# A change to a kernel

A Trainium2 kernel in Tile for eight cores. Each change is traced through the code before it is run; then its result is given, and at the end why.

## The inputs

From the reference program:

~~~python
D_MODEL = 1024
BATCH = 1
SEQ = 1024
DEPTH = 1
CHUNK = 64
N_MEM = 256
MEM_HEADS = 4
MEM_HEAD_DIM = D_MODEL // MEM_HEADS
MIX_WIDTH = D_MODEL
HG_WIDTH = MIX_WIDTH // 2
HG_HEADS = 4
HG_HEAD_DIM = HG_WIDTH // HG_HEADS
SB_WIDTH = MIX_WIDTH - HG_WIDTH
SB_HEADS = 8
SB_HEAD_DIM = SB_WIDTH // SB_HEADS
SB_BLOCK = 128
D_FF = 2816
IN_COLS = 4 * HG_WIDTH + 3 * SB_WIDTH
EPS = 1e-6
kernel_name = "hybrid_hgrn2_stickbreaking_macaron_layer"
_drawn_inputs = setup_float32
def setup_float32(seed: int = 0) -> dict:
    key = jax.random.key(0)
    ks = jax.random.split(key, 24)
    f32 = jnp.float32
    def w(k, shape, fan_in, gain=1.0):
        return (jax.random.normal(k, shape, f32) * (gain * fan_in ** -0.5)).astype(f32)
    def norm_gain(k, shape):
        return (1.0 + 0.02 * jax.random.normal(k, shape, f32)).astype(f32)
    return {
        "x": jax.random.normal(ks[0], (BATCH, SEQ, D_MODEL), f32),
        "mem": jax.random.normal(ks[1], (BATCH, N_MEM, D_MODEL), f32),
        "ffn1_norm": norm_gain(ks[2], (DEPTH, D_MODEL)),
        "ffn1_w_gu": w(ks[3], (DEPTH, D_MODEL, 2 * D_FF), D_MODEL),
        "ffn1_w_down": w(ks[4], (DEPTH, D_FF, D_MODEL), D_FF),
        "mix_norm": norm_gain(ks[5], (DEPTH, D_MODEL)),
        "w_in": w(ks[6], (DEPTH, D_MODEL, IN_COLS), D_MODEL),
        "hg_lb_raw": (0.5 * jax.random.normal(ks[7], (DEPTH + 1, HG_WIDTH), f32)).astype(f32),
        "hg_gnorm": norm_gain(ks[8], (DEPTH, HG_WIDTH)),
        "sb_gnorm": norm_gain(ks[9], (DEPTH, SB_WIDTH)),
        "w_out": w(ks[10], (DEPTH, MIX_WIDTH, D_MODEL), MIX_WIDTH),
        "mem_q_norm": norm_gain(ks[11], (DEPTH, D_MODEL)),
        "mem_kv_norm": norm_gain(ks[12], (DEPTH, D_MODEL)),
        "mem_w_q": w(ks[13], (DEPTH, D_MODEL, D_MODEL), D_MODEL),
        "mem_w_kv": w(ks[14], (DEPTH, D_MODEL, 2 * D_MODEL), D_MODEL),
        "mem_w_o": w(ks[15], (DEPTH, D_MODEL, D_MODEL), D_MODEL),
        "ffn2_norm": norm_gain(ks[16], (DEPTH, D_MODEL)),
        "ffn2_w_gu": w(ks[17], (DEPTH, D_MODEL, 2 * D_FF), D_MODEL),
        "ffn2_w_down": w(ks[18], (DEPTH, D_FF, D_MODEL), D_FF),
        "final_norm": norm_gain(ks[19], (D_MODEL,)),
    }
def setup_float32(seed=0):
    import zlib
    import numpy as np
    out = dict(_drawn_inputs(seed))
    spreads = {}
    factors = {'ffn1_norm': 5.357,
     'mix_norm': 2.816,
     'hg_gnorm': 8.0,
     'sb_gnorm': 14.311,
     'mem_q_norm': 8.0,
     'mem_kv_norm': 8.0,
     'ffn2_norm': 8.0,
     'final_norm': 8.052}
    for name, (base, spread) in spreads.items():
        noise = np.random.default_rng([zlib.crc32(name.encode()), seed]).standard_normal(out[name].shape)
        drawn = base * np.exp(spread * noise) if base else spread * noise
        out[name] = __import__('jax').numpy.asarray(drawn.astype(out[name].dtype))
    for name, factor in factors.items():
        out[name] = (out[name] * factor).astype(out[name].dtype)
    return out
def setup_inputs():
    return {k: jnp.asarray(v).astype(jnp.bfloat16) for k, v in setup_float32(0).items()}
~~~

## The kernel

This version passes the check below. Parts that the changes do not touch are left out, as marked.

~~~python
from concourse import mybir
import concourse.bass as bass
from concourse.masks import make_identity
BF = mybir.dt.bfloat16
F32 = mybir.dt.float32
H = mybir.dt.float16
A = mybir.ActivationFunctionType
ALU = mybir.AluOpType
AX = mybir.AxisListType
ET = mybir.EngineType
ALL = [list(range(8))]
EPS = 1e-6
RC = 63488
R2 = RC + 15872
R3 = R2 + 49152
E0 = 33792
# ... lines 17 to 19 left out
def kernel(tc, ins, outs):
    nc = tc.nc
    with (
        tc.sbuf_pool(name="P", bufs=1) as P,
        tc.sbuf_pool(name="R", bufs=1) as R,
# ... lines 25 to 31 stand in the diff
    V, S, G, T = nc.vector, nc.scalar, nc.gpsimd, nc.tensor
    pid = nc.sync.partition_id()
    flight = []
    def rt(shape, dt, off, name):
        return R.tile(shape, dt, name=name, offset=off)
    def mm():
        return PSM.tile([128, 512], F32, name="mm")
    def acc():
        return PSA.tile([128, 512], F32, name="acc")
    def trp(dt=H):
        return PST.tile([128, 8, 128], dt, name="tr")
    def load(o, i):
        ins_ = nc.sync.dma_start(out=o, in_=i)
        if len(flight) >= IN_FLIGHT:
            tc.add_manual_dep(ins_.ins, flight[-IN_FLIGHT].ins.name,
# ... lines 47 to 50 left out
    def copy(eng, o, i):
        if eng is S:
            S.activation(o, i, A.Copy)
        else:
            eng.tensor_copy(o, i)
    def bc(ap, n):
        return ap.unsqueeze(2).to_broadcast([ap.shape[0], ap.shape[1], n])
    def mid_bc(ap, n, m):
        return ap.unsqueeze(1).to_broadcast([ap.shape[0], n, m])
    def bcast(cc, dst, src, sem, kind="rearrange", pattern="R p S f -> S p R f"):
        cc.remote_dma_broadcast_einops(dst[:], src[:], remote_sem=sem, **{kind: pattern})
    r1 = rt([128, 8, 256], H, RC, "r1")
    r2 = rt([128, 8, 96], H, RC + 4096, "r2")
    qT = rt([64, 8, 128], H, RC + 5632, "qT")
    kT = rt([64, 8, 128], H, RC + 7680, "kT")
    vr = rt([128, 8, 64], H, RC + 9728, "vr")
    fr = rt([128, 8, 128], H, RC + 10752, "fr")
    qr = rt([128, 8, 128], H, RC + 12800, "qr")
    ir = rt([128, 8, 64], H, RC + 14848, "ir")
# ... lines 70 to 76 stand in the diff
    wg1h = wg1[:].bitcast(H)
    wgv = ins["ffn1_w_gu"][0].rearrange("(k p) (two c) -> p k two c", p=128, two=2)
# ... lines 79 to 84 stand in the diff
            load(wg1[:, ks, 256 * two:256 * two + 256], wgv[:, ks, two, bass.ds(pid * 256, 256)])
    for t in range(1, 8):
        load(xs[t][:], x3[t])
    for two in range(2):
# ... lines 89 to 94 stand in the diff
    V.tensor_copy(ident_h[:], ident[:])
    onesf = P.tile([128, 128], F32, name="onesf")
    V.memset(onesf[:], 1.0)
# ... lines 98 to 101 left out
    def pow_rstd(dst):
        V.tensor_scalar(dst, dst, 1.0 / 1024, EPS, op0=ALU.mult, op1=ALU.add)
        G.tensor_tensor(dst, dst, mhalf[:, 0:dst.shape[1]], op=ALU.pow)
    vps = trp(BF)
    T.transpose(vps[:, 0, 0:8], vrow[0:8, :], ident[0:8, 0:8])
# ... lines 107 to 123 stand in the diff
            xt = rt([128, 8, 128], BF, 16384 + 2048 * t, f"xT{t}")
            ps = trp(BF)
            for k in range(8):
                T.transpose(ps[:, k, :], xs[t][:, k * 128:(k + 1) * 128], ident[:])
            copy(V, xt[:], ps[:])
            xT.append(xt)
        def gate_up(t, a, c0, w):
            ps = mm()
            for k in range(8):
                T.matmul(ps[:, 0:2 * w], xT[t][:, k, :], wg1h[:, k, c0:c0 + 2 * w], start=(k == 0), stop=(k == 7))
            so = (t % 2) * 256
            S.activation(sil[:, so:so + w], ps[:, 0:w], A.Silu, scale=ss1[:, t:t + 1])
# ... lines 136 to 180 stand in the diff
        mT = rt([128, 8, 256], H, 53760, "mT")
        wd1 = []
        wdv = ins["ffn1_w_down"][0].rearrange("(n two p) c -> n p two c", p=128, two=2)
        for n in range(11):
            w = rt([128, 2, 1024], BF, R2 + 4096 * n, f"wd1_{n}")
# ... lines 186 to 188 left out
            if n == 1:
# ... lines 190 to 192 left out
                wkvv = ins["mem_w_kv"][0].rearrange("(k p) (two c) -> p k two c", p=128, two=2)
                for two in range(2):
                    load(wkv[:, :, two, :], wkvv[:, :, two, bass.ds(pid * 128, 128)])
            if n == 8:
                xown = P.tile([128, 1024], BF, name="xr0")
# ... lines 198 to 220 stand in the diff
            T.matmul(ps[:, 0:256], wkv[:, k, 0, :], mT[:, k, :], start=(k == 0), stop=(k == 7))
        S.activation(kvs[:, 0:256], ps[:, 0:256], A.Copy)
        for n in range(2):
            ps = mm()
# ... lines 225 to 230 stand in the diff
        r2f = r2[:].rearrange("p r f -> p (r f)")
        def transposes(dst, src, c0, n, eng):
            ps = trp()
# ... lines 234 to 256 stand in the diff
                pow_rstd(dst)
# ... lines 258 to 304 stand in the diff
                V.tensor_tensor(d4[:, :, hh, :], psv[p0], mid_bc(rbf[p0], 4, 128), op=ALU.mult)
        def proj_N(n, dst):
            ps = mm()
# ... lines 308 to 318 stand in the diff
        V.tensor_tensor(lbw[:, 0:1], vt[:, 44:45], vt[:, 45:46], op=ALU.subtract)
        V.tensor_scalar(lbw[:, 1:2], lbw[:, 0:1], 40.0, -40.0, op0=ALU.min, op1=ALU.max)
        e = rt([128, 1024], F32, 18432, "e")
        L1 = rt([128, 1024], F32, 22528, "L1")
        L2 = rt([128, 1024], F32, 26624, "L2")
        B = rt([128, 1024], F32, 30720, "B")
        S.activation(lbw[:, 2:3], lbw[:, 1:2], A.Exp)
        S.activation(lbw[:, 3:4], lbw[:, 2:3], A.Ln, bias=1.0)
        V.tensor_tensor(lbw[:, 4:5], lbw[:, 1:2], lbw[:, 3:4], op=ALU.subtract)
        S.activation(lbw[:, 5:6], lbw[:, 4:5], A.Exp)
        frf = fr[:].rearrange("p r t -> p (r t)")
        qrf = qr[:].rearrange("p r t -> p (r t)")
        V.tensor_scalar(frf, frf, -1.0, 44.0, op0=ALU.mult, op1=ALU.min)
# ... lines 332 to 373 stand in the diff
        load(ghg[:], ins["hg_gnorm"][0].partition_broadcast(128))
        wout = rt([128, 8, 1024], BF, R2, "wout")
        wmq = rt([128, 8, 1024], BF, R2 + 16384, "wmq")
        wmo = rt([128, 8, 1024], BF, R2 + 32768, "wmo")
        for w, n in ((wout, "w_out"), (wmq, "mem_w_q"), (wmo, "mem_w_o")):
# ... lines 379 to 383 left out
        def load_wg2(b):
            w = rt([128, 2, 8, 352], BF, R3 + 11264 * b if b < 5 else 11264 * (b - 5), f"wg2_{b}")
            for two in range(2):
                for kh in range(2):
                    load(w[:, two, 4 * kh:4 * kh + 4, :], wg2v[:, 4 * kh:4 * kh + 4, two, b, :])
# ... lines 389 to 395 stand in the diff
        off.append(off[-1])
        sp = rt([128, 4608], H, 0, "sp")
        sw = rt([128, 4608], H, 9216, "sw")
        qTn = rt([64, 1024], H, 32768, "qTn")
        qTf = qT[:].rearrange("p r t -> p (r t)")
        S.preload_act_table_set("softplus")
        pieces = []
# ... lines 403 to 409 left out
        for j, c, w in pieces:
            ps = mm()
            o = off[j] + c
            T.matmul(ps[:, 0:w], kT[:, j, :], qTf[:, j * 128 + c:j * 128 + c + w], start=True, stop=(c > 0),
                     skip_group_check=True)
            if c == 0:
                T.matmul(ps[:, 0:128], ident[:], mneg[:], start=False, stop=True, skip_group_check=True)
            S.activation(sp[:, o:o + w], ps[:, 0:w], A.Softplus, scale=0.125)
            lo = max(c, 128)
            if lo < c + w:
                V.tensor_tensor(sp[:, off[j] + lo:o + w], sp[:, off[j] + lo:o + w],
# ... lines 421 to 455 stand in the diff
            for cc_ in range(4):
                c = 4 * g + cc_
                for i in range(4):
                    n = 32 * (i + 1)
                    T.matmul(psv[0:n, cc_, 32 * i:32 * i + 32],
# ... lines 461 to 478 stand in the diff
                     skip_group_check=True)
            if c == 0:
                T.matmul(ps[:, 0:128], ident[:], mpos[:], start=False, stop=False, skip_group_check=True)
            lo = max(c, 128)
            if lo < c + w:
                T.matmul(ps[:, lo - c:w], mstr[:], sp[:, off[j + 1] + lo - 128:off[j + 1] + c + w - 128],
# ... lines 485 to 497 stand in the diff
    for b in range(5, 8):
# ... lines 499 to 512 stand in the diff
    hst = P.tile([128, 12], F32, name="hst")
    def head_norm(src, nh, hd, c0, dst):
        f = src[:].rearrange("p r v -> p (r v)")
        V.tensor_tensor(sqh[:], f, f, op=ALU.mult)
        st = hst[:, c0:c0 + nh]
        V.tensor_reduce(st, sqh[:].rearrange("p (h d) -> p h d", h=nh), AX.X, ALU.add)
        S.activation(st, st, A.Ln, scale=1.0 / hd, bias=epst[:])
# ... lines 520 to 562 stand in the diff
            for dc in range(2):
                r_ = (2 * g + hh) * 2 + dc
                T.matmul(psv[:, hh, :], q2T[:, r_, :], kva[:, r_, 0:256], start=(dc == 0), stop=(dc == 1))
        mx = mst[:, 2 * g:2 * g + 2]
        V.tensor_reduce(mx, psv, AX.X, ALU.max)
        V.tensor_scalar(mx, mx, rs3[:], -1.0, op0=ALU.mult, op1=ALU.mult)
        for hh in range(2):
# ... lines 570 to 585 stand in the diff
            r_ = 4 * g + r4
            for n in range(2):
# ... lines 588 to 639 stand in the diff
~~~

## The check

Each version is built for the chip and then run in the instruction-level simulator with its race detector on. The run must end, and the outputs must be finite and agree with the reference within bounds. A version can fail by a data race, a semaphore race, a deadlock, NaN or inf, wrong values, a read of memory that it has not written, or a refusal by the build. The simulator fills memory that was never written with NaN and refuses most reads of bytes that still belong to an earlier tile. Tile gives a tile its slot at its first write; tiles of one tag take their slots in the order in which the code first writes them, while other ready work may be reordered; a deadlock over slots is found when the kernel is built.

## Change 1, to the kernel above

~~~diff
--- before.py
+++ after.py
@@ -25,7 +25,7 @@
         tc.psum_pool(name="PSA", bufs=2) as PSA,
         tc.psum_pool(name="PSM", bufs=4) as PSM,
         tc.psum_pool(name="PST", bufs=2) as PST,
-        tc.manual_schedule(engines={ET.Pool, ET.SP, ET.Activation}),
+        tc.manual_schedule(engines={ET.Pool, ET.SP, ET.Activation, ET.DVE, ET.PE}),
     ):
         body(tc, nc, ins, outs[0], P, R, PSA, PSM, PST)
 def body(tc, nc, ins, out, P, R, PSA, PSM, PST):
@@ -70,7 +70,6 @@
     kva = P.tile([128, 8, 512], H, name="kva")
     osr = P.tile([128, 8, 64], H, name="osr")
     ohr = P.tile([128, 8, 64], H, name="ohr")
-    S.preload_act_table_set("silu_and_others")
     x3 = ins["x"][0].rearrange("(t p) c -> t p c", p=128)
     xs = [rt([128, 1024], BF, 2048 * t, f"x{t}") for t in range(8)]
     wg1 = rt([128, 8, 704], BF, 32768, "wg1")
@@ -79,6 +78,11 @@
     vrow = P.tile([46, 128], BF, name="vrow")
     load(xs[0][:], x3[0])
     S.dma_start(out=vrow[0:8, :], in_=ins["ffn1_norm"][0].rearrange("(k p) -> k p", p=128))
+    S.preload_act_table_set("silu_and_others")
+    for i, n in enumerate(("mix_norm", "mem_q_norm", "mem_kv_norm", "ffn2_norm")):
+        S.dma_start(out=vrow[8 * i + 8:8 * i + 16, :], in_=ins[n][0].rearrange("(k p) -> k p", p=128))
+    S.dma_start(out=vrow[40:44, :], in_=ins["sb_gnorm"][0].rearrange("(k p) -> k p", p=128))
+    S.dma_start(out=vrow[44:46, :], in_=ins["hg_lb_raw"][:, :])
     for kh in range(2):
         ks = slice(4 * kh, 4 * kh + 4)
         for two in range(2):
@@ -89,6 +93,13 @@
         load(wg1[:, :, 512 + 96 * two:608 + 96 * two], wgv[:, :, two, bass.ds(pid * 96 + 2048, 96)])
     zer = P.tile([128, 128], BF, name="zer")
     V.memset(zer[:], 0.0)
+    warm = P.tile([128, 512], BF, name="hT")
+    V.memset(warm[:], 0.0)
+    def keep_warm(n):
+        ps = acc()
+        for _ in range(n):
+            T.matmul(ps[:], zer[:], warm[:], start=True, stop=True)
+    keep_warm(10)
     ident = P.tile([128, 128], BF, name="ident")
     make_identity(nc, ident[:])
     ident_h = P.tile([128, 128], H, name="ident_h")
@@ -107,17 +118,15 @@
     vt0 = P.tile([128, 8], F32, name="vt0")
     V.tensor_copy(vt0[:], vps[:, 0, 0:8])
     cc1 = tc.collective(replica_groups=ALL,
-                        shared_outs=[t[:] for t in (r1, r2, kva, fr, qT, kT, vr, qr, ir, ohr, osr)], sems=8)
+                        shared_outs=[t[:] for t in (r1, r2, kva, fr, qT, kT, vr, qr, ir, ohr, osr)], sems=9)
     with cc1 as cc:
-        s_r1, s_r2, s_kv, s_f, s_sb, s_qi, s_oh, s_os = cc.sems
+        s_r1, s_r2, s_kv, s_f, s_sb, s_q, s_iv, s_oh, s_os = cc.sems
         ss1 = P.tile([128, 8], F32, name="ss1")
         sqj = P.tile([128, 1024], BF, name="sqj")
         a1 = rt([128, 8, 256], H, 44032, "a1")
         a2 = rt([128, 8, 96], H, 48128, "a2")
         sil = P.tile([128, 512], H, name="sil")
         xT = []
-        for k in range(8):
-            V.tensor_scalar(wg1h[:, k, 0:512], wg1[:, k, 0:512], vt0[:, k:k + 1], None, op0=ALU.mult)
         def prep(t):
             S.activation(sqj[:], xs[t][:], A.Square, accum_out=ss1[:, t:t + 1])
             pow_rstd(ss1[:, t:t + 1])
@@ -136,45 +145,11 @@
             V.scalar_tensor_tensor(a[:, t, :], ps[:, w:2 * w], ss1[:, t:t + 1], sil[:, so:so + w],
                                    op0=ALU.mult, op1=ALU.mult)
         prep(0)
+        for k in range(4):
+            V.tensor_scalar(wg1h[:, k, 0:512], wg1[:, k, 0:512], vt0[:, k:k + 1], None, op0=ALU.mult)
         prep(1)
-        for t in range(8):
-            if t + 2 < 8:
-                prep(t + 2)
-            gate_up(t, a1, 0, 256)
-        bcast(cc, r1, a1, s_r1)
-        for i, n in enumerate(("mix_norm", "mem_q_norm", "mem_kv_norm", "ffn2_norm")):
-            S.dma_start(out=vrow[8 * i + 8:8 * i + 16, :], in_=ins[n][0].rearrange("(k p) -> k p", p=128))
-        S.dma_start(out=vrow[40:44, :], in_=ins["sb_gnorm"][0].rearrange("(k p) -> k p", p=128))
-        S.dma_start(out=vrow[44:46, :], in_=ins["hg_lb_raw"][:, :])
-        for k in range(8):
-            V.tensor_scalar(wg1h[:, k, 512:704], wg1[:, k, 512:704], vt0[:, k:k + 1], None, op0=ALU.mult)
-        for t in range(8):
-            gate_up(t, a2, 512, 96)
-        bcast(cc, r2, a2, s_r2)
-        trii = P.tile([128, 128], H, name="trii")
-        G.memset(trii[:], 1.0)
-        G.affine_select(out=trii[:], in_=trii[:], compare_op=ALU.is_ge, fill=0.0, base=0,
-                        pattern=[[-1, 128]], channel_multiplier=1)
-        mstr = P.tile([128, 128], H, name="mstr")
-        G.memset(mstr[:], 1.0)
-        G.affine_select(out=mstr[:], in_=mstr[:], compare_op=ALU.is_gt, fill=0.0, base=0,
-                        pattern=[[1, 128]], channel_multiplier=-1)
-        mincl = P.tile([128, 128], H, name="mincl")
-        G.memset(mincl[:], 1.0)
-        G.affine_select(out=mincl[:], in_=mincl[:], compare_op=ALU.is_ge, fill=0.0, base=0,
-                        pattern=[[1, 128]], channel_multiplier=-1)
-        mneg = P.tile([128, 128], BF, name="mneg")
-        G.memset(mneg[:], 0.0)
-        G.affine_select(out=mneg[:], in_=mneg[:], compare_op=ALU.is_gt, fill=-1e6, base=0,
-                        pattern=[[1, 128]], channel_multiplier=-1)
-        mpos = P.tile([128, 128], BF, name="mpos")
-        G.memset(mpos[:], 0.0)
-        G.affine_select(out=mpos[:], in_=mpos[:], compare_op=ALU.is_gt, fill=1e6, base=0,
-                        pattern=[[1, 128]], channel_multiplier=-1)
-        vps = trp(BF)
-        T.transpose(vps[:, 0, 0:46], vrow[:, :], ident[0:46, 0:46])
-        vt = P.tile([128, 46], F32, name="vt")
-        V.tensor_copy(vt[:], vps[:, 0, 0:46])
+        for k in range(4, 8):
+            V.tensor_scalar(wg1h[:, k, 0:512], wg1[:, k, 0:512], vt0[:, k:k + 1], None, op0=ALU.mult)
         wkv = rt([128, 8, 2, 128], BF, R3 + 49152, "wkv")
         mem = rt([128, 2, 1024], BF, 49664, "mem")
         memh = mem[:].bitcast(H)
@@ -198,23 +173,60 @@
                 load(xown[:], ins["x"][0][bass.ds(pid * 128, 128), :])
         winv = ins["w_in"][0].rearrange("(k p) c -> p k c", p=128)
         wg_in = {}
-        for i, (n, c0) in enumerate((("f", 512), ("sq", 2048), ("sk", 2560), ("sv", 3072), ("q", 0), ("i", 1024), ("g", 1536))):
+        for i, (n, c0) in enumerate((("f", 512), ("sq", 2048), ("sk", 2560), ("q", 0), ("i", 1024), ("sv", 3072), ("g", 1536))):
             w = rt([128, 8, 512], BF, R3 + 8192 * i, f"win_{n}")
             for half in range(4):
                 ks = slice(2 * half, 2 * half + 2)
                 load(w[:, ks, :], winv[:, ks, c0:c0 + 512])
             wg_in[n] = w
         ssm = P.tile([128, 2], F32, name="ssm")
-        for t in range(2):
-            S.activation(sqj[:], mem[:, t, :], A.Square, accum_out=ssm[:, t:t + 1])
-        S.preload_act_table_set("natural_log_exp_and_others")
-        pow_rstd(ssm[:])
-        for t in range(2):
+        for t in range(8):
+            if t + 2 < 8:
+                prep(t + 2)
+            gate_up(t, a1, 0, 256)
+            if t == 4:
+                trii = P.tile([128, 128], H, name="trii")
+                G.memset(trii[:], 1.0)
+                G.affine_select(out=trii[:], in_=trii[:], compare_op=ALU.is_ge, fill=0.0, base=0,
+                                pattern=[[-1, 128]], channel_multiplier=1)
+                mstr = P.tile([128, 128], H, name="mstr")
+                G.memset(mstr[:], 1.0)
+                G.affine_select(out=mstr[:], in_=mstr[:], compare_op=ALU.is_gt, fill=0.0, base=0,
+                                pattern=[[1, 128]], channel_multiplier=-1)
+                mincl = P.tile([128, 128], H, name="mincl")
+                G.memset(mincl[:], 1.0)
+                G.affine_select(out=mincl[:], in_=mincl[:], compare_op=ALU.is_ge, fill=0.0, base=0,
+                                pattern=[[1, 128]], channel_multiplier=-1)
+                mneg = P.tile([128, 128], BF, name="mneg")
+                G.memset(mneg[:], 0.0)
+                G.affine_select(out=mneg[:], in_=mneg[:], compare_op=ALU.is_gt, fill=-1e6, base=0,
+                                pattern=[[1, 128]], channel_multiplier=-1)
+                mpos = P.tile([128, 128], BF, name="mpos")
+                G.memset(mpos[:], 0.0)
+                G.affine_select(out=mpos[:], in_=mpos[:], compare_op=ALU.is_gt, fill=1e6, base=0,
+                                pattern=[[1, 128]], channel_multiplier=-1)
+                vps = trp(BF)
+                T.transpose(vps[:, 0, 0:46], vrow[:, :], ident[0:46, 0:46])
+                vt = P.tile([128, 46], F32, name="vt")
+                V.tensor_copy(vt[:], vps[:, 0, 0:46])
+            if t == 5:
+                for k in range(8):
+                    V.tensor_scalar(wg1h[:, k, 512:704], wg1[:, k, 512:704], vt0[:, k:k + 1], None, op0=ALU.mult)
+            if t == 6:
+                for m in range(2):
+                    S.activation(sqj[:], mem[:, m, :], A.Square, accum_out=ssm[:, m:m + 1])
+                pow_rstd(ssm[:])
+        bcast(cc, r1, a1, s_r1)
+        def mem_T(t):
             V.tensor_scalar(memh[:, t, :], mem[:, t, :], ssm[:, t:t + 1], None, op0=ALU.mult)
             ps = trp()
             for k in range(8):
                 T.transpose(ps[:, k, :], memh[:, t, k * 128:(k + 1) * 128], ident_h[:])
             V.tensor_tensor(mT[:, :, t * 128:(t + 1) * 128], ps[:], bc(vt[:, 24:32], 128), op=ALU.mult)
+        for t in range(3):
+            gate_up(t, a2, 512, 96)
+            if t < 2:
+                mem_T(t)
         kvs = P.tile([128, 512], H, name="kvs")
         ps = mm()
         for k in range(8):
@@ -225,6 +237,10 @@
             for k in range(8):
                 T.matmul(ps[:, 0:128], mT[:, k, n * 128:(n + 1) * 128], wkv[:, k, 1, :], start=(k == 0), stop=(k == 7))
             S.activation(kvs[:, 256 + n * 128:384 + n * 128], ps[:, 0:128], A.Copy)
+        for t in range(3, 8):
+            gate_up(t, a2, 512, 96)
+        S.preload_act_table_set("natural_log_exp_and_others")
+        bcast(cc, r2, a2, s_r2)
         bcast(cc, kva, kvs, s_kv, "repeat", "R p f -> S p R f")
         aT = rt([128, 22, 128], H, 57856, "aT")
         r1f = r1[:].rearrange("p r f -> p (r f)")
@@ -234,23 +250,25 @@
             for c in range(n):
                 T.transpose(ps[:, c, :], src[:, c * 128:(c + 1) * 128], ident_h[:])
             copy(eng, dst[:, c0:c0 + n, :], ps[:, 0:n, :])
+        y0, y1 = acc(), acc()
+        def down(y, h, lo, hi):
+            for c in range(lo, hi):
+                T.matmul(y[:], aT[:, c, :], wd1[c // 2][:, c % 2, h * 512:(h + 1) * 512],
+                         start=(c == 0), stop=(c == 21))
         cc.wait_inc(s_r1, 16, acquire=[r1[:]])
         transposes(aT, r1f[:, 0:1024], 0, 8, V)
         transposes(aT, r1f[:, 1024:2048], 8, 8, S)
+        for h, y in ((0, y0), (1, y1)):
+            down(y, h, 0, 16)
         cc.wait_inc(s_r2, 16, acquire=[r2[:]])
         transposes(aT, r2f[:, :], 16, 6, V)
-        y0, y1 = acc(), acc()
-        for lo, hi in ((0, 16), (16, 22)):
-            for h, y in ((0, y0), (1, y1)):
-                for c in range(lo, hi):
-                    T.matmul(y[:], aT[:, c, :], wd1[c // 2][:, c % 2, h * 512:(h + 1) * 512],
-                             start=(c == 0), stop=(c == 21))
+        for h, y in ((0, y0), (1, y1)):
+            down(y, h, 16, 22)
         ssr = P.tile([128, 16], F32, name="ssr")
-        def finish_residual(y0, y1, scale, xin, xout, col):
-            for h, y in ((0, y0), (1, y1)):
-                sl = slice(h * 512, (h + 1) * 512)
-                V.scalar_tensor_tensor(xout[:, sl], y[:], scale, xin[:, sl], op0=ALU.mult, op1=ALU.add)
-                S.activation(sqj[:, sl], xout[:, sl], A.Square, accum_out=ssr[:, col + h:col + h + 1])
+        def residual(h, y, scale, xin, xout, col):
+            sl = slice(h * 512, (h + 1) * 512)
+            V.scalar_tensor_tensor(xout[:, sl], y[:], scale, xin[:, sl], op0=ALU.mult, op1=ALU.add)
+            S.activation(sqj[:, sl], xout[:, sl], A.Square, accum_out=ssr[:, col + h:col + h + 1])
         def rstd_of(dst, col, pool):
             V.tensor_tensor(dst, ssr[:, col:col + 1], ssr[:, col + 1:col + 2], op=ALU.add)
             if pool:
@@ -258,47 +276,46 @@
             else:
                 S.activation(dst, dst, A.Ln, scale=1.0 / 1024, bias=epst[:])
                 S.activation(dst, dst, A.Exp, scale=-0.5)
-        def normT(xb, g0):
+        def residual_T(y0, y1, scale, xin, xout, col, g0):
             hT = P.tile([128, 8, 128], H, name="hT")
-            for h in range(2):
+            for h, y in ((0, y0), (1, y1)):
+                residual(h, y, scale, xin, xout, col)
                 ps = trp()
                 for c in range(4):
-                    T.transpose(ps[:, c, :], xb[:, (4 * h + c) * 128:(4 * h + c + 1) * 128], ident_h[:])
+                    T.transpose(ps[:, c, :], xout[:, (4 * h + c) * 128:(4 * h + c + 1) * 128], ident_h[:])
                 V.tensor_tensor(hT[:, 4 * h:4 * h + 4, :], ps[:, 0:4, :],
                                 bc(vt[:, g0 + 4 * h:g0 + 4 * h + 4], 128), op=ALU.mult)
             return hT
+        def col_proj(w, c0, hT, after=None):
+            ps = mm()
+            psv = ps[:].rearrange("p (h t) -> p h t", h=4)
+            for c in range(4):
+                for k in range(4):
+                    T.matmul(psv[:, c, :], w[:, k, c0 + c * 128:c0 + (c + 1) * 128], hT[:, k, :],
+                             start=(k == 0), stop=False, skip_group_check=True)
+            for c in range(4):
+                for k in range(4, 8):
+                    T.matmul(psv[:, c, :], w[:, k, c0 + c * 128:c0 + (c + 1) * 128], hT[:, k, :],
+                             start=False, stop=(k == 7), skip_group_check=True)
+            return psv
         x1 = P.tile([128, 1024], H, name="xr1")
-        finish_residual(y0, y1, 0.5, xown, x1, 0)
-        h2T = normT(x1, 8)
+        h2T = residual_T(y0, y1, 0.5, xown, x1, 0, 8)
         rs2 = P.tile([128, 1], F32, name="rs2")
         rstd_of(rs2[:], 0, True)
         dg = P.tile([128, 128], F32, name="dg")
         V.tensor_scalar(dg[:], ident[:], rs2[:], None, op0=ALU.mult)
-        rbp = mm()
-        T.matmul(rbp[:, 0:128], onesf[:], dg[:], start=True, stop=True)
         rbf = P.tile([128, 128], F32, name="rbf")
-        S.activation(rbf[:], rbp[:, 0:128], A.Copy)
         sqs = rt([64, 8, 128], H, 34816, "sqs")
         sks = rt([64, 8, 128], H, 36864, "sks")
         vs = rt([128, 8, 64], H, 38912, "vs")
         fs = rt([128, 8, 128], H, 39936, "fs")
         qs = rt([128, 8, 128], H, 41984, "qs")
         is_ = rt([128, 8, 64], H, 44032, "is")
-        def proj_T(n):
-            ps = mm()
-            psv = ps[:].rearrange("p (h t) -> p h t", h=4)
-            for c in range(4):
-                for k in range(8):
-                    T.matmul(psv[:, c, :], wg_in[n][:, k, c * 128:(c + 1) * 128], h2T[:, k, :],
-                             start=(k == 0), stop=(k == 7))
-            return psv
-        def proj_hg(n, dst):
-            psv = proj_T(n)
+        def proj_hg(psv, dst):
             for d in range(2):
                 V.tensor_tensor(dst[:].rearrange("p (h d) t -> p h d t", d=2)[:, :, d, :], psv,
                                 mid_bc(rbf[:], 4, 128), op=ALU.mult)
-        def proj_sb(n, dst):
-            psv = proj_T(n)
+        def proj_sb(psv, dst):
             d4 = dst[:].rearrange("d (c h) t -> d c h t", h=2)
             for hh in range(2):
                 p0 = slice(64 * hh, 64 * hh + 64)
@@ -308,11 +325,15 @@
             for k in range(8):
                 T.matmul(ps[:], h2T[:, k, :], wg_in[n][:, k, :], start=(k == 0), stop=(k == 7))
             S.activation(dst, ps[:], A.Copy, scale=rs2[:])
-        proj_hg("f", fs)
+        pf = col_proj(wg_in["f"], 0, h2T)
+        rbp = mm()
+        T.matmul(rbp[:, 0:128], onesf[:], dg[:], start=True, stop=True)
+        S.activation(rbf[:], rbp[:, 0:128], A.Copy)
+        proj_hg(pf, fs)
         bcast(cc, fr, fs, s_f)
-        proj_sb("sq", sqs)
+        proj_sb(col_proj(wg_in["sq"], 0, h2T), sqs)
         bcast(cc, qT, sqs, s_sb)
-        proj_sb("sk", sks)
+        proj_sb(col_proj(wg_in["sk"], 0, h2T), sks)
         bcast(cc, kT, sks, s_sb)
         cc.wait_inc(s_f, 16, acquire=[fr[:]])
         lbw = P.tile([128, 8], F32, name="lbw")
@@ -332,42 +353,14 @@
         S.activation(e[:], frf, A.Exp)
         S.activation(L1[:], e[:], A.Ln, bias=1.0)
         S.activation(L2[:], e[:], A.Ln, scale=lbw[:, 5:6], bias=1.0)
+        Lk = rt([128, 1024], F32, 53248, "Lk")
+        V.scalar_tensor_tensor(Lk[:], frf, lbw[:, 3:4], L1[:], op0=ALU.subtract, op1=ALU.subtract)
+        proj_hg(col_proj(wg_in["q"], 0, h2T), qs)
+        bcast(cc, qr, qs, s_q)
+        proj_N("i", is_[:].rearrange("p s f -> p (s f)"))
+        bcast(cc, ir, is_, s_iv)
         proj_N("sv", vs[:].rearrange("p s f -> p (s f)"))
-        bcast(cc, vr, vs, s_sb)
-        proj_hg("q", qs)
-        bcast(cc, qr, qs, s_qi)
-        proj_N("i", is_[:].rearrange("p s f -> p (s f)"))
-        bcast(cc, ir, is_, s_qi)
-        V.tensor_tensor_scan(B[:], L2[:], L1[:], 0.0, op0=ALU.add, op1=ALU.subtract)
-        V.scalar_tensor_tensor(L1[:], frf, lbw[:, 3:4], L1[:], op0=ALU.subtract, op1=ALU.subtract)
-        Bs = B[:].rearrange("p (n t) -> p n t", t=32)
-        B4 = B[:].rearrange("p (c i t) -> p c i t", c=8, i=4)
-        mids = B4[:, :, :, 15]
-        D = rt([128, 1024], F32, 26624, "D")
-        Eq = rt([128, 1024], BF, 45056, "Eq")
-        Kb = rt([128, 8, 4, 32], BF, 47104, "Kb")
-        Qm = rt([128, 1024], BF, 49152, "Qm")
-        Qi = rt([128, 8, 4, 32], BF, 51200, "Qi")
-        V.tensor_tensor(D[:].rearrange("p (n t) -> p n t", t=32), Bs, Bs[:, :, 15:16].to_broadcast([128, 32, 32]),
-                        op=ALU.subtract)
-        S.activation(Eq[:], D[:], A.Exp)
-        ww = P.tile([128, 8, 4, 4], F32, name="ww")
-        wwh = P.tile([128, 8, 4, 4], BF, name="wwh")
-        fsc = P.tile([128, 7, 4], F32, name="fsc")
-        fsh = P.tile([128, 7, 4], BF, name="fsh")
-        dcy = P.tile([128, 8], F32, name="dcy")
-        V.tensor_tensor(ww[:], mids.unsqueeze(3).to_broadcast([128, 8, 4, 4]),
-                        mids.unsqueeze(2).to_broadcast([128, 8, 4, 4]), op=ALU.subtract)
-        V.tensor_scalar(ww[:], ww[:], 0.0, None, op0=ALU.min)
-        S.activation(wwh[:], ww[:], A.Exp)
-        V.tensor_tensor(fsc[:], B4[:, 1:8, :, 15], B4[:, 0:7, 3, 15:16].to_broadcast([128, 7, 4]), op=ALU.subtract)
-        S.activation(fsh[:], fsc[:], A.Exp)
-        V.memset(dcy[:, 0:1], 0.0)
-        S.activation(dcy[:, 1:8], fsc[:, :, 3], A.Exp)
-        V.tensor_tensor(L1[:], L1[:], D[:], op=ALU.subtract)
-        S.activation(Kb[:].rearrange("p c i t -> p (c i t)"), L1[:], A.Exp)
-        dcb = rt([128, 64, 8], F32, 20480, "dcb")
-        G.tensor_copy(dcb[:], mid_bc(dcy[:], 64, 8))
+        bcast(cc, vr, vs, s_iv)
         gx = rt([128, 512], H, 57856, "gx")
         proj_N("g", gx[:])
         ghg = rt([128, 512], BF, 58880, "ghg")
@@ -389,7 +382,29 @@
             wg2.append(w)
         for b in range(5):
             load_wg2(b)
-        cc.wait_inc(s_sb, 48, acquire=[qT[:], kT[:], vr[:]])
+        V.tensor_tensor_scan(B[:], L2[:], L1[:], 0.0, op0=ALU.add, op1=ALU.subtract)
+        Bs = B[:].rearrange("p (n t) -> p n t", t=32)
+        B4 = B[:].rearrange("p (c i t) -> p c i t", c=8, i=4)
+        mids = B4[:, :, :, 15]
+        D = rt([128, 1024], F32, 26624, "D")
+        Eq = rt([128, 1024], BF, 45056, "Eq")
+        Kb = rt([128, 8, 4, 32], BF, 47104, "Kb")
+        Qm = rt([128, 1024], BF, 49152, "Qm")
+        Qi = rt([128, 8, 4, 32], BF, 51200, "Qi")
+        V.tensor_tensor(D[:].rearrange("p (n t) -> p n t", t=32), Bs, Bs[:, :, 15:16].to_broadcast([128, 32, 32]),
+                        op=ALU.subtract)
+        V.tensor_tensor(Lk[:], Lk[:], D[:], op=ALU.subtract)
+        ww = P.tile([128, 8, 4, 4], F32, name="ww")
+        wwh = P.tile([128, 8, 4, 4], BF, name="wwh")
+        fsc = P.tile([128, 7, 4], F32, name="fsc")
+        fsh = P.tile([128, 7, 4], BF, name="fsh")
+        dcy = P.tile([128, 8], F32, name="dcy")
+        V.tensor_tensor(ww[:], mids.unsqueeze(3).to_broadcast([128, 8, 4, 4]),
+                        mids.unsqueeze(2).to_broadcast([128, 8, 4, 4]), op=ALU.subtract)
+        V.tensor_scalar(ww[:], ww[:], 0.0, None, op0=ALU.min)
+        V.tensor_tensor(fsc[:], B4[:, 1:8, :, 15], B4[:, 0:7, 3, 15:16].to_broadcast([128, 7, 4]), op=ALU.subtract)
+        V.memset(dcy[:, 0:1], 0.0)
+        cc.wait_inc(s_sb, 32, acquire=[qT[:], kT[:]])
         off = [0]
         for j in range(8):
             off.append(off[-1] + (8 - j) * 128)
@@ -421,35 +436,46 @@
                                 sp[:, off[j + 1] + lo - 128:off[j + 1] + c + w - 128], op=ALU.add)
         V.tensor_scalar(qTn[:], qTf, -0.125, None, op0=ALU.mult)
         S.preload_act_table_set("natural_log_exp_and_others")
-        cc.wait_inc(s_qi, 32, acquire=[qr[:], ir[:]])
-        V.tensor_tensor(Qm[:], qrf, Eq[:], op=ALU.mult)
+        S.activation(wwh[:], ww[:], A.Exp)
+        S.activation(Kb[:].rearrange("p c i t -> p (c i t)"), Lk[:], A.Exp)
+        S.activation(Eq[:], D[:], A.Exp)
+        S.activation(fsh[:], fsc[:], A.Exp)
+        S.activation(dcy[:, 1:8], fsc[:, :, 3], A.Exp)
         Qm4 = Qm[:].rearrange("p (c i t) -> p c i t", c=8, i=4)
-        Ki = [None]
-        ko = 53248
-        for i in (3, 1, 2):
+        Ki = [Kb, None, None, None]
+        for i, ko, eng in ((3, 53248, V), (1, 55296, G), (2, 56320, G)):
             ki = rt([128, 8, i + 1, 32], BF, ko, f"ki{i}")
-            ko += 512 * (i + 1)
-            V.tensor_tensor(ki[:], Kb[:, :, 0:i + 1, :], wwh[:, :, i, 0:i + 1].unsqueeze(3).to_broadcast([128, 8, i + 1, 32]),
-                            op=ALU.mult)
-            Ki.append(ki)
-        Ki = [Kb, Ki[2], Ki[3], Ki[1]]
+            eng.tensor_tensor(ki[:], Kb[:, :, 0:i + 1, :],
+                              wwh[:, :, i, 0:i + 1].unsqueeze(3).to_broadcast([128, 8, i + 1, 32]), op=ALU.mult)
+            Ki[i] = ki
+        dcb = rt([128, 64, 8], F32, 20480, "dcb")
+        G.tensor_copy(dcb[:], mid_bc(dcy[:], 64, 8))
         KdN = rt([128, 8, 128], BF, 18432, "KdN")
-        ps = trp(BF)
-        for c in range(8):
-            T.transpose(ps[:, c, :], Ki[3][:, c, :, :].rearrange("p i t -> p (i t)"), ident[:])
-        V.tensor_copy(KdN[:], ps[:])
-        V.tensor_tensor(Qi[:, 1:8, :, :].rearrange("p c i t -> p (c i) t"),
-                        Qm4[:, 1:8, :, :].rearrange("p c i t -> p (c i) t"),
-                        bc(fsh[:].rearrange("p c i -> p (c i)"), 32), op=ALU.mult)
-        kvp = mm()
-        kvp3 = kvp[:].rearrange("p (v c) -> p v c", c=8)
-        for c in range(8):
-            T.matmul(kvp3[:, :, c], KdN[:, c, :], ir[:, c, :], start=True, stop=True, skip_group_check=True)
         Sal = rt([128, 64, 8], BF, 22528, "Sal")
-        V.tensor_tensor_scan(Sal[:].rearrange("p v c -> p (v c)"), dcb[:].rearrange("p v c -> p (v c)"),
-                             kvp[:], 0.0, op0=ALU.mult, op1=ALU.add)
         At = rt([128, 8, 128], H, 23552, "At")
-        for g in range(2):
+        oss = rt([128, 8, 64], H, 30720, "oss")
+        ohs = rt([128, 8, 64], H, 31744, "ohs")
+        op_ = acc()
+        opv = op_[:].rearrange("p (c v) -> p c v", c=8)
+        def hg_state():
+            ps = trp(BF)
+            for c in range(8):
+                T.transpose(ps[:, c, :], Ki[3][:, c, :, :].rearrange("p i t -> p (i t)"), ident[:])
+            cc.wait_inc(s_q, 16, acquire=[qr[:]])
+            V.tensor_tensor(Qm[:], qrf, Eq[:], op=ALU.mult)
+            V.tensor_copy(KdN[:], ps[:])
+            V.tensor_tensor(Qi[:, 1:8, :, :].rearrange("p c i t -> p (c i) t"),
+                            Qm4[:, 1:8, :, :].rearrange("p c i t -> p (c i) t"),
+                            bc(fsh[:].rearrange("p c i -> p (c i)"), 32), op=ALU.mult)
+        def hg_kv():
+            cc.wait_inc(s_iv, 32, acquire=[ir[:], vr[:]])
+            kvp = mm()
+            kvp3 = kvp[:].rearrange("p (v c) -> p v c", c=8)
+            for c in range(8):
+                T.matmul(kvp3[:, :, c], KdN[:, c, :], ir[:, c, :], start=True, stop=True, skip_group_check=True)
+            V.tensor_tensor_scan(Sal[:].rearrange("p v c -> p (v c)"), dcb[:].rearrange("p v c -> p (v c)"),
+                                 kvp[:], 0.0, op0=ALU.mult, op1=ALU.add)
+        def hg_att(g):
             ps = mm()
             psv = ps[:].rearrange("p (c t) -> p c t", c=4)
             T.matmul(ps[:], zer[:], Qm[:, 0:512], start=True, stop=False, skip_group_check=True)
@@ -461,18 +487,16 @@
                              Ki[i][:, c, 0:i + 1, :].rearrange("p i t -> p (i t)"), Qm4[:, c, i, :],
                              start=False, stop=(cc_ == 3 and i == 3), skip_group_check=True)
             V.tensor_tensor(At[:, 4 * g:4 * g + 4, :], psv, mid_bc(mincl[:], 4, 128), op=ALU.mult)
-        op_ = acc()
-        opv = op_[:].rearrange("p (c v) -> p c v", c=8)
-        for c in range(8):
-            T.matmul(opv[:, c, :], At[:, c, :], ir[:, c, :], start=True, stop=(c == 0))
-            if c:
-                T.matmul(opv[:, c, :], Qi[:, c, :, :].rearrange("p i t -> p (i t)"), Sal[:, :, c - 1],
-                         start=False, stop=True)
-        oss = rt([128, 8, 64], H, 30720, "oss")
-        ohs = rt([128, 8, 64], H, 31744, "ohs")
-        V.tensor_copy(ohs[:].rearrange("p c v -> p (c v)"), op_[:])
-        bcast(cc, ohr, ohs, s_oh)
-        for j, c, w in pieces:
+        def hg_out():
+            for c in range(8):
+                T.matmul(opv[:, c, :], At[:, c, :], ir[:, c, :], start=True, stop=(c == 0))
+                if c:
+                    T.matmul(opv[:, c, :], Qi[:, c, :, :].rearrange("p i t -> p (i t)"), Sal[:, :, c - 1],
+                             start=False, stop=True)
+            V.tensor_copy(ohs[:].rearrange("p c v -> p (c v)"), op_[:])
+            bcast(cc, ohr, ohs, s_oh)
+        ops = acc()
+        def sb_weights(j, c, w):
             ps = mm()
             o = off[j] + c
             T.matmul(ps[:, 0:w], kT[:, j, :], qTn[:, j * 128 + c:j * 128 + c + w], start=True, stop=False,
@@ -485,13 +509,28 @@
                          start=False, stop=False, skip_group_check=True)
             T.matmul(ps[:, 0:w], trii[:], sp[:, o:o + w], start=False, stop=True, skip_group_check=True)
             S.activation(sw[:, o:o + w], ps[:, 0:w], A.Exp, scale=-1.0)
-        ops = acc()
-        for i in range(8):
-            for j in range(i + 1):
+        def sb_values(j):
+            for i in range(j, 8):
                 o = off[j] + (i - j) * 128
-                T.matmul(ops[:, i * 64:(i + 1) * 64], sw[:, o:o + 128], vr[:, j, :], start=(j == 0), stop=(j == i))
+                T.matmul(ops[:, i * 64:(i + 1) * 64], sw[:, o:o + 128], vr[:, j, :], start=(j == i), stop=(j == 0),
+                         skip_group_check=True)
+        hg_steps = {3: hg_state, 5: hg_kv, 6: lambda: hg_att(0), 7: lambda: hg_att(1), 9: hg_out}
+        for n, (j, c, w) in enumerate(pieces):
+            sb_weights(j, c, w)
+            if n in hg_steps:
+                hg_steps[n]()
+        for j in reversed(range(8)):
+            sb_values(j)
         V.tensor_copy(oss[:].rearrange("p c v -> p (c v)"), ops[:])
         bcast(cc, osr, oss, s_os)
+        ge = rt([128, 512], F32, 59904, "ge")
+        gs = rt([128, 512], H, 61952, "gs")
+        V.tensor_scalar(ge[:], gx[:], -1.0, 44.0, op0=ALU.mult, op1=ALU.min)
+        S.activation(ge[:], ge[:], A.Exp)
+        S.activation(ge[:], ge[:], A.Ln, bias=1.0)
+        S.activation(gs[:], ge[:], A.Exp, scale=-1.0)
+        V.tensor_tensor(gx[:], gx[:], ghg[:], op=ALU.mult)
+        V.tensor_tensor(gx[:], gx[:], gs[:], op=ALU.mult)
         cc.wait_inc(s_kv, 16, acquire=[kva[:]])
         cc.wait_inc(s_oh, 16, acquire=[ohr[:]])
         cc.wait_inc(s_os, 16, acquire=[osr[:]])
@@ -499,14 +538,6 @@
         load_wg2(b)
     wd2 = []
     wdv2 = ins["ffn2_w_down"][0].rearrange("(n two p) c -> n p two c", p=128, two=2)
-    ge = rt([128, 512], F32, 59904, "ge")
-    V.tensor_scalar(ge[:], gx[:], -1.0, 44.0, op0=ALU.mult, op1=ALU.min)
-    S.activation(ge[:], ge[:], A.Exp)
-    S.activation(ge[:], ge[:], A.Ln, bias=1.0)
-    gs = rt([128, 512], H, 61952, "gs")
-    S.activation(gs[:], ge[:], A.Exp, scale=-1.0)
-    V.tensor_tensor(gx[:], gx[:], ghg[:], op=ALU.mult)
-    V.tensor_tensor(gx[:], gx[:], gs[:], op=ALU.mult)
     sqh = rt([128, 512], BF, E0 + 0, "sqh")
     on = rt([128, 1024], H, E0 + 2048, "on")
     oT = rt([128, 8, 128], H, E0 + 4096, "oT")
@@ -520,43 +551,36 @@
         S.activation(st, st, A.Exp, scale=-0.5)
         V.tensor_tensor(dst.rearrange("p (h d) -> p h d", h=nh), f.rearrange("p (h d) -> p h d", h=nh),
                         bc(st, hd), op=ALU.mult)
+    y0, y1 = acc(), acc()
+    def w_out(lo, hi):
+        for h, y in ((0, y0), (1, y1)):
+            for c in range(lo, hi):
+                T.matmul(y[:], oT[:, c, :], wout[:, c, h * 512:(h + 1) * 512], start=(c == 0), stop=(c == 7))
     head_norm(ohr, 4, 128, 8, on[:, 0:512])
     V.tensor_tensor(on[:, 0:512], on[:, 0:512], gx[:], op=ALU.mult)
     ps = trp()
     for c in range(4):
         T.transpose(ps[:, c, :], on[:, c * 128:(c + 1) * 128], ident_h[:])
     V.tensor_copy(oT[:, 0:4, :], ps[:, 0:4, :])
+    w_out(0, 4)
     head_norm(osr, 8, 64, 0, on[:, 512:1024])
     ps = trp()
     for c in range(4):
         T.transpose(ps[:, c, :], on[:, 512 + c * 128:640 + c * 128], ident_h[:])
     V.tensor_tensor(oT[:, 4:8, :], ps[:, 0:4, :], bc(vt[:, 40:44], 128), op=ALU.mult)
-    y0 = acc()
-    y1 = acc()
-    order = [0, 1, 2, 3, 4, 5, 6, 7]
-    for lo in (0, 4):
-        for h, y in ((0, y0), (1, y1)):
-            for n in range(lo, lo + 4):
-                c = order[n]
-                T.matmul(y[:], oT[:, c, :], wout[:, c, h * 512:(h + 1) * 512], start=(n == 0), stop=(n == 7))
+    w_out(4, 8)
     x2 = P.tile([128, 1024], H, name="xr0")
-    finish_residual(y0, y1, 1.0, x1, x2, 2)
-    h3T = normT(x2, 16)
+    h3T = residual_T(y0, y1, 1.0, x1, x2, 2, 16)
     rs3 = P.tile([128, 1], F32, name="rs3")
     rstd_of(rs3[:], 2, False)
     V.tensor_scalar(rs3[:], rs3[:], 0.0625, None, op0=ALU.mult)
     q2T = rt([128, 8, 128], H, E0 + 6144, "q2T")
-    for g in range(2):
-        ps = mm()
-        psv = ps[:].rearrange("p (h t) -> p h t", h=4)
-        for c in range(4):
-            for k in range(8):
-                T.matmul(psv[:, c, :], wmq[:, k, (4 * g + c) * 128:(4 * g + c + 1) * 128], h3T[:, k, :],
-                         start=(k == 0), stop=(k == 7))
-        copy(S if g else V, q2T[:, 4 * g:4 * g + 4, :], psv)
     pr = rt([128, 4, 256], H, E0 + 8192, "pr")
     mst = P.tile([128, 12], F32, name="mst")
-    for g in range(2):
+    pT = rt([128, 8, 128], H, E0 + 10240, "pT")
+    o2T = rt([128, 8, 128], H, E0 + 12288, "o2T")
+    dgh = P.tile([128, 4, 128], H, name="sil")
+    def scores(g):
         ps = mm()
         psv = ps[:].rearrange("p (h n) -> p h n", h=2)
         for hh in range(2):
@@ -570,16 +594,19 @@
             h = 2 * g + hh
             S.activation(pr[:, h, :], psv[:, hh, :], A.Exp, scale=rs3[:], bias=mst[:, h:h + 1],
                          accum_out=mst[:, 4 + h:5 + h])
-    V.reciprocal(mst[:, 8:12], mst[:, 4:8])
-    V.tensor_tensor(pr[:], pr[:], bc(mst[:, 8:12], 256), op=ALU.mult)
-    pT = rt([128, 8, 128], H, E0 + 10240, "pT")
-    ps = trp()
-    for h in range(4):
-        for n in range(2):
-            T.transpose(ps[:, 2 * h + n, :], pr[:, h, n * 128:(n + 1) * 128], ident_h[:])
-    copy(V, pT[:], ps[:])
-    o2T = rt([128, 8, 128], H, E0 + 12288, "o2T")
-    for g in range(2):
+    def probs_T(g):
+        V.reciprocal(mst[:, 8 + 2 * g:10 + 2 * g], mst[:, 4 + 2 * g:6 + 2 * g])
+        for hh in range(2):
+            h = 2 * g + hh
+            V.tensor_scalar(dgh[:, h, :], ident_h[:], mst[:, 8 + h:9 + h], None, op0=ALU.mult)
+        ps = mm()
+        psv = ps[:].rearrange("p (r t) -> p r t", r=4)
+        for hh in range(2):
+            h = 2 * g + hh
+            for n in range(2):
+                T.matmul(psv[:, 2 * hh + n, :], pr[:, h, n * 128:(n + 1) * 128], dgh[:, h, :], start=True, stop=True)
+        copy(S if g else V, pT[:, 4 * g:4 * g + 4, :], psv)
+    def values(g):
         ps = mm()
         psv = ps[:].rearrange("p (r t) -> p r t", r=4)
         for r4 in range(4):
@@ -588,52 +615,81 @@
                 T.matmul(psv[:, r4, :], kva[:, r_, 256 + n * 128:384 + n * 128], pT[:, (r_ // 2) * 2 + n, :],
                          start=(n == 0), stop=(n == 1))
         copy(S if g else V, o2T[:, 4 * g:4 * g + 4, :], psv)
-    y0 = acc()
-    y1 = acc()
-    for h, y in ((0, y0), (1, y1)):
-        for c in range(8):
-            T.matmul(y[:], o2T[:, c, :], wmo[:, c, h * 512:(h + 1) * 512], start=(c == 0), stop=(c == 7))
+    copy(V, q2T[:, 0:4, :], col_proj(wmq, 0, h3T))
+    psv = col_proj(wmq, 512, h3T)
+    scores(0)
+    copy(S, q2T[:, 4:8, :], psv)
+    scores(1)
+    probs_T(0)
+    values(0)
+    probs_T(1)
+    values(1)
+    y0, y1 = acc(), acc()
+    for lo, hi in ((0, 4), (4, 8)):
+        for h, y in ((0, y0), (1, y1)):
+            for c in range(lo, hi):
+                T.matmul(y[:], o2T[:, c, :], wmo[:, c, h * 512:(h + 1) * 512], start=(c == 0), stop=(c == 7))
     for n in range(11):
         w = rt([128, 2, 1024], BF, R2 + 4096 * n, f"wd2_{n}")
         for two in range(2):
             load(w[:, two, :], wdv2[n][:, two, :])
         wd2.append(w)
     x3_ = P.tile([128, 1024], H, name="xr1")
-    finish_residual(y0, y1, 1.0, x2, x3_, 4)
-    h4T = normT(x3_, 32)
+    h4T = residual_T(y0, y1, 1.0, x2, x3_, 4, 32)
+    S.preload_act_table_set("silu_and_others")
     rs4 = P.tile([128, 1], F32, name="rs4")
     rstd_of(rs4[:], 4, True)
-    S.preload_act_table_set("silu_and_others")
     gfin = rt([128, 1024], BF, E0 + 27648, "gfin")
     S.dma_start(out=gfin[:], in_=ins["final_norm"][:].partition_broadcast(128))
     af = rt([128, 2816], H, E0 + 14336, "af")
     aT2 = rt([128, 22, 128], H, E0 + 19968, "aT2")
+    done = 0
     for b in range(8):
         pg = mm()
         pu = mm()
         for two, p_ in ((0, pg), (1, pu)):
             for k in range(8):
                 T.matmul(p_[:, 0:352], h4T[:, k, :], wg2[b][:, two, k, :], start=(k == 0), stop=(k == 7))
+        ready = 352 * b // 128
+        if ready > done:
+            transposes(aT2, af[:, done * 128:ready * 128], done, ready - done, V)
+            done = ready
         sl = sil[:, 0:352]
         S.activation(sl, pg[:, 0:352], A.Silu, scale=rs4[:])
         V.scalar_tensor_tensor(af[:, b * 352:(b + 1) * 352], pu[:, 0:352], rs4[:], sl,
                                op0=ALU.mult, op1=ALU.mult)
-    yall = rt([128, 8, 1024], BF, R3, "yall")
-    with tc.collective(replica_groups=ALL, shared_outs=[yall[:]], sems=1) as cc:
-        for c0, n, eng in ((0, 4, V), (4, 4, S), (8, 4, V), (12, 4, S), (16, 3, V), (19, 3, S)):
-            transposes(aT2, af[:, c0 * 128:(c0 + n) * 128], c0, n, eng)
-        y0 = acc()
-        y1 = acc()
-        for h, y in ((0, y0), (1, y1)):
-            for c in range(22):
-                T.matmul(y[:], aT2[:, c, :], wd2[c // 2][:, c % 2, h * 512:(h + 1) * 512],
-                         start=(c == 0), stop=(c == 21))
-        x4 = rt([128, 1024], F32, E0 + 0, "x4")
-        finish_residual(y0, y1, 0.5, x3_, x4, 6)
-        rs5 = P.tile([128, 1], F32, name="rs5")
+    y0, y1 = acc(), acc()
+    def down2(y, h, lo, hi):
+        for c in range(lo, hi):
+            T.matmul(y[:], aT2[:, c, :], wd2[c // 2][:, c % 2, h * 512:(h + 1) * 512],
+                     start=(c == 0), stop=(c == 21))
+    x4 = rt([128, 1024], F32, E0 + 0, "x4")
+    u0 = rt([128, 512], H, E0 + 4096, "u0")
+    u1 = rt([128, 514], BF, E0 + 5120, "u1")
+    ya0 = rt([128, 8, 512], H, R3, "ya0")
+    ya1 = rt([128, 8, 514], BF, R3 + 8192, "ya1")
+    yn = rt([128, 8, 512], BF, R3 + 16416, "yn")
+    rs5 = P.tile([128, 1], F32, name="rs5")
+    with tc.collective(replica_groups=ALL, shared_outs=[ya0[:], ya1[:]], sems=2) as cc:
+        s_y0, s_y1 = cc.sems
+        down2(y0, 0, 0, 19)
+        transposes(aT2, af[:, 19 * 128:22 * 128], 19, 3, V)
+        down2(y0, 0, 19, 22)
+        residual(0, y0, 0.5, x3_, x4, 6)
+        V.tensor_tensor(u0[:], x4[:, 0:512], gfin[:, 0:512], op=ALU.mult)
+        bcast(cc, ya0, u0, s_y0, "repeat", "R p f -> S p R f")
+        down2(y1, 1, 0, 22)
+        residual(1, y1, 0.5, x3_, x4, 6)
         rstd_of(rs5[:], 6, True)
-        yb = rt([128, 1024], BF, E0 + 25600, "yb")
-        V.scalar_tensor_tensor(yb[:], x4[:], rs5[:], gfin[:], op0=ALU.mult, op1=ALU.mult)
-        bcast(cc, yall, yb, cc.sems[0], "repeat", "R p f -> S p R f")
-        cc.wait_inc(cc.sems[0], 16, acquire=[yall[:]])
-    nc.sync.dma_start(out=out[0].rearrange("(r p) c -> p r c", p=128), in_=yall[:])
+        V.tensor_copy(u1[:, 512:514].bitcast(F32), rs5[:])
+        V.scalar_tensor_tensor(u1[:, 0:512], x4[:, 512:1024], rs5[:], gfin[:, 512:1024], op0=ALU.mult, op1=ALU.mult)
+        bcast(cc, ya1, u1, s_y1, "repeat", "R p f -> S p R f")
+        cc.wait_inc(s_y0, 16, acquire=[ya0[:]])
+        cc.wait_inc(s_y1, 16, acquire=[ya1[:]])
+    ov = out[0].rearrange("(r p) c -> p r c", p=128)
+    for q in range(2):
+        nc.sync.dma_start(out=ov[:, 4 * q:4 * q + 4, 512:1024], in_=ya1[:, 4 * q:4 * q + 4, 0:512])
+    for r in range(8):
+        V.tensor_scalar(yn[:, r, :], ya0[:, r, :], ya1[:, r, 512:514].bitcast(F32), None, op0=ALU.mult)
+        if r % 4 == 3:
+            nc.sync.dma_start(out=ov[:, r - 3:r + 1, 0:512], in_=yn[:, r - 3:r + 1, :])
~~~

### Trace

1. The hunks in order.
   - `manual_schedule` gains DVE and PE.
   - The ACT table preload now stands behind the first `vrow` DMA, and the other `vrow` DMAs move to the front.
   - `warm` is a new `P` tile named "hT", and `keep_warm(10)` uses one `acc`.
   - `sems` goes from 8 to 9: `s_qi` becomes `s_q`, and `s_iv` counts `ir` and `vr`.
   - The `wg1h` scaling is split around `prep`. The masks, `vt` and memory sums move into the `t` loop, and `mem_T` goes between `gate_up` calls on `a2`.
   - `w_in` load order changes. `down`, `residual` and `residual_T` are new.
   - `col_proj` splits k into halves inside one `mm` bank.
   - `Lk` is added at R 53248, and the `s_sb` wait drops to 32.
   - Exps move after softplus. The HG steps become closures run between `sb_weights` calls, and `sb_values` runs j downward.
   - The gate code moves earlier, and `w_out` is split.
   - `dgh` is a `P` tile named "sil". `scores`, `probs_T` and `values` are split by g.
   - The final transposes are spread out, and the output goes by two broadcasts plus a late scaling.

2. Semaphores. `s_sb` now receives only `bcast(cc, qT, sqs, s_sb)` and `bcast(cc, kT, sks, s_sb)`. At 16 each the total is 32, matching `cc.wait_inc(s_sb, 32, ...)`. `s_q` receives one, waited at 16. `s_iv` receives `ir` and `vr`, waited at 32. `s_y0` and `s_y1` have one broadcast each, waited at 16. The nine names unpacked equal `sems=9`. The counts agree.

3. Is `vt` written before it is read? It is written at t == 4 from `vps`, transposed out of `vrow[:, :]`. Rows 0–7, 8–39, 40–43 and 44–45 are all loaded by S DMAs earlier in the code. The first use is `bc(vt[:, 24:32], 128)` in `mem_T`, after the loop. `ssm` is complete at t == 6, also before `mem_T`. `wg1h[:, k, 512:704]` is scaled at t == 5, before the first `gate_up(t, a2, ...)`. These close.

4. What decides slot sharing in `P`? `mm()` is `return PSM.tile([128, 512], F32, name="mm")`, with no variable, and is called far more than four times on `bufs=4`. `name` must therefore be the shared tag. `P` has `bufs=1`, so equal names in `P` take turns on one slot.

5. The "hT" turns: `warm`, then h2T, h3T, h4T. `warm` is last read by `keep_warm(10)`. h2T is last read by `proj_N("g")`, before the first write of h3T. h3T is last read by the second `col_proj(wmq, 512, h3T)`, before h4T. Each tile's readers precede the next tile's writer, so this tag is sound. "xr0" likewise: `xown` is last read in the first `residual_T`, before `x2`.

6. PSUM slots. `PSA` has 2: `keep_warm`'s tile, then `y0`/`y1`, then `op_`/`ops`. `op_` is drained in `hg_out` and `ops` by the copy to `oss`, before the next `y0, y1` matmuls. `PSM` has 4: `pf` and `rbp` are held together, and `psv` from the second `col_proj` is held over `scores(0)`, which makes at most three. The counts fit.

7. The "sil" turns: does every access of the first tile precede the first write of the second? The first is `sil = P.tile([128, 512], H, name="sil")`, first written in `gate_up` by `S.activation(sil[:, so:so + w], ...)`. The second is `dgh = P.tile([128, 4, 128], H, name="sil")`, first written in `probs_T(0)` by `V.tensor_scalar(dgh[:, h, :], ident_h[:], ...)`. Both need 1024 bytes per partition.

8. After `probs_T`, the FFN2 loop has `sl = sil[:, 0:352]`, then `S.activation(sl, pg[:, 0:352], A.Silu, scale=rs4[:])`, and `sl` is read by `V.scalar_tensor_tensor`. The diff runs without a gap from the `dgh` line to that loop, and `sil` is not rebound there. These are eight further writes and eight further reads of the first tile, after the second tile's first write in the code.

9. The cycle. A tile's release depends on all its accessors, so `sil` is released only after the `b = 7` read. `dgh` cannot take the one slot before that release. The Silu at b = 0 reads `pg`, computed from `h4T`, which comes from `y0`/`y1` over `o2T`, from `values`, from `pT`, from `T.matmul(..., pr[...], dgh[:, h, :], ...)`. So `sil`'s last access needs `dgh`, and `dgh` needs `sil`'s release. V is also now in program order, so `dgh`'s write stands ahead of the FFN2 reads on the same queue. No reordering could open the cycle, since the data chain alone closes it.

10. Could `dgh` use a second slot? `tc.sbuf_pool(name="P", bufs=1)` gives one per tag. No line closes the suspicion.

11. `col_proj`, one bank, four groups of 128 columns. For c = 0, k = 0..3 run with `start` at k = 0, and then c = 1 starts. The Trainium skill's PSUM page says a starting matmul clears the written bits of the whole 2 KiB bank over its quadrants, and a later non-starting matmul overwrites where the bit is clear. After c = 3, groups 0, 1 and 2 have clear bits. Then c = 0, k = 4 overwrites, losing the sum over k = 0..3. Group 3 keeps its bits. Three of four groups lose half their contraction, in "f", "sq", "sk", "q" and both `wmq` calls. `skip_group_check=True` only mutes a check.

12. `sb_values` has the same trait. At j = 7, i = 7 starts. At j = 6, i = 6 starts and clears column group 7's bits, so the following i = 7 matmul overwrites j = 7's term. At j = 0 the start at i = 0 clears all bits, so groups 1..7 retain only their j = 0 product. Finite and wrong.

13. Remaining places. `hg_att` starts once, with a `zer` matmul over the whole bank, and then accumulates, which is sound. `opv` finishes each c before the next starts. `u1[:, 512:514].bitcast(F32)` sits at byte 1024 of its row, 4-byte aligned. G's `ki` products read SBUF only, which GpSimd may do. `ya1` is 8 × 514 × 2 = 8224 bytes, so `yn` at R3 + 16416 begins right after it.

14. Weighing. The two faults found above hold on every schedule: the cycle over the one "sil" slot, and the sums lost in PSUM. The slot cycle is met first, when the kernel is built, before any value is computed. The sums in PSUM would still be wrong if the slot did not block. The forecast is a deadlock found at the build.

Verdict before the run: it deadlocks (chance of passing: 4 in 100).

### Result

The version deadlocked.

~~~text
concourse.bass_interp.DeadlockException: Deadlock detected!
Tile sil_1405 (needed by I-1493, InstTensorScalarPtr from kernel.py::601) is waiting for a slot of tag 'sil' (without tag= or offset=, a tile's tag is its name) of pool 'P' (bufs=1); all of that tag's slots are held by sil_195.
Tile wd2_8_1572 (needed by I-1573, InstDMACopy from kernel.py::44) is waiting for a slot of tag 'offset=112128 bytes=4096 bufs=1 align_bytes=32' of pool 'R' (bufs=1); live tiles on the bytes of that tag's free slots: wmo_973.
If the tiles on a line above must be live at the same time, raise bufs= for their tag or give some of them another tag.
If tiles on the same bytes must be live at the same time, give one of them other bytes, for example with offset= or a larger ring window.
Core 0, ins I-1494, InstTensorScalarPtr from kernel.py::601 deadlocked waiting for instruction I-1493, InstTensorScalarPtr from kernel.py::601 to start in instruction I-1494
Core 0, ins I-1496, InstMatmult from kernel.py::607 deadlocked waiting for instruction I-1493, InstTensorScalarPtr from kernel.py::601 to complete in instruction I-1496
Core 0, ins I-1497, InstMatmult from kernel.py::607 deadlocked waiting for instruction I-1493, InstTensorScalarPtr from kernel.py::601 to complete in instruction I-1497
Core 0, ins I-1497, InstMatmult from kernel.py::607 deadlocked waiting for instruction I-1496, InstMatmult from kernel.py::607 to start in instruction I-1497
Core 0, ins I-1498, InstMatmult from kernel.py::607 deadlocked waiting for instruction I-1497, InstMatmult from kernel.py::607 to start in instruction I-1498
Core 0, ins I-1499, InstMatmult from kernel.py::607 deadlocked waiti
~~~

## Why change 1 failed

Another version passed the same check. Against the failing version (the hunks that bear on the fault; 3 others are left out):

~~~diff
--- before.py
+++ after.py
@@ -642,6 +642,7 @@
     gfin = rt([128, 1024], BF, E0 + 27648, "gfin")
     S.dma_start(out=gfin[:], in_=ins["final_norm"][:].partition_broadcast(128))
     af = rt([128, 2816], H, E0 + 14336, "af")
+    sil = P.tile([128, 512], H, name="sil")
     aT2 = rt([128, 22, 128], H, E0 + 19968, "aT2")
     done = 0
     for b in range(8):
~~~

Pool `P` has `bufs=1`, and the message states that without `tag=` or `offset=` a tile's tag is its name. `dgh = P.tile([128, 4, 128], H, name="sil")` therefore needs the one slot that the early `sil` (`sil_195`) holds.

`sil` is first written in `gate_up`. It is still read and written in the FFN2 loop through `sl = sil[:, 0:352]`, so its release, which depends on all its accessors, comes after that loop.

The first write of `dgh`, in `probs_T(0)` (`I-1493`, waiting as `sil_1405`), needs that release. The loop's Silu reads `pg`, made from `h4T`, which descends through `o2T`, `values` and `pT` from the matmul on `dgh`. Each side waits for the other. The `I-1494`, `I-1496` and `I-1497` lines are what queues behind it. `wd2_8_1572` waiting on `wmo_973` is likely a consequence as well, since `wmo` is read only by the matmuls after `values`.

The repair writes `sil = P.tile([128, 512], H, name="sil")` again before the FFN2 loop. The early tile's last access is then in the `a2` pass, `dgh` follows it, and a third tile follows `dgh`. This cures the cycle: the three uses are disjoint in time.

On a chip. The build stops while the instructions are being ordered, so no program exists and nothing reaches a chip.

The trace in hindsight. The forecast was right, and by the real cause. Steps 4 and 7 to 10 decided it: one slot per name, and `sil` accessed again after the first write of `dgh`. The message confirms the holder and the waiter that they name.

Step 8 is false in one point: the diff does not run without a gap from the `dgh` line to that loop. Two stretches between its hunks, of 7 and 2 lines, are absent; they stand in the printed kernel and do not rebind `sil`, so the step's conclusion holds.

The second fault, in steps 11 and 12, was not run here. Whether the passing version changes these starts cannot be read from the one hunk printed. The PSUM page's rule on written bits supports both steps. The deadlock settles neither.

To carry over. When a new tile takes an existing name in a `bufs=1` pool, look for any later use of the older tile through its Python variable, and ask whether that use depends on the new tile.
